# A change to a kernel

A Trainium2 kernel in raw Bass. Each change is traced through the code before it is run; then its result is given, and at the end why.

## The inputs

From the reference program:

~~~python
D_MODEL = 1024
BATCH = 1
SEQ = 256
DEPTH = 2
GRID_W = 64
CTX_LEN = 256
HEAD_DIM = 64
ROPE_THETA = 10000.0
NORM_EPS = 1e-6
NEG_INF = -1e30
A_HEADS = 8
A_KV_HEADS = 2
A_WINDOW = 128
A_BLOCK = 128
B_HEADS = 8
NA_ROWS = 8
NA_COLS = 16
NA_COL_BLOCK = 16
NA_BAND = 32
C_HEADS = 4
C_VDIM = 2 * HEAD_DIM
C_BLOCK = 128
PEER_HEADS = 8
PEER_KEYS = 128
PEER_TOPK = 16
PEER_QDIM = 256
N_EXPERTS = PEER_KEYS * PEER_KEYS
PEER_CHUNK = 128
A_Q_W = A_HEADS * HEAD_DIM
A_KV_W = A_KV_HEADS * HEAD_DIM
B_W = B_HEADS * HEAD_DIM
C_QK_W = C_HEADS * 2 * HEAD_DIM
C_V_W = C_HEADS * C_VDIM
IN_SPLITS = (A_Q_W, A_KV_W, A_KV_W, B_W, B_W, B_W, C_QK_W, C_QK_W, C_V_W, D_MODEL, D_MODEL, D_MODEL)
IN_W = 6912
kernel_name = "hybrid_dit_gqa_natten_diffattn_peer"
_drawn_inputs = setup_inputs
def setup_inputs(seed: int = 0) -> dict:
    key = jax.random.key(seed)
    ks = jax.random.split(key, 24)
    D = D_MODEL
    def nrm(k, shape, s):
        return jax.random.normal(k, shape, jnp.float32) * s
    return {
        "x": nrm(ks[0], (BATCH, SEQ, D), 1.0),
        "c": nrm(ks[1], (BATCH, D), 1.0),
        "ctx": nrm(ks[2], (BATCH, CTX_LEN, D), 1.0),
        "c_ctx": nrm(ks[3], (D,), 1.0),
        "w_mod": nrm(ks[4], (DEPTH, D, 6 * D), 0.5 * D ** -0.5),
        "b_mod": nrm(ks[5], (DEPTH, 6 * D), 0.01),
        "g_norm1": 1.0 + nrm(ks[6], (DEPTH, D), 0.05),
        "g_norm2": 1.0 + nrm(ks[7], (DEPTH, D), 0.05),
        "w_in": nrm(ks[8], (DEPTH, D, IN_W), D ** -0.5),
        "a_sink": nrm(ks[9], (DEPTH, A_HEADS), 0.5),
        "b_rpb": nrm(ks[10], (DEPTH, B_HEADS, 2 * NA_ROWS - 1, 2 * NA_COLS - 1), 0.1),
        "c_lambda": nrm(ks[11], (DEPTH, 4, HEAD_DIM), 0.1),
        "c_subln": 1.0 + nrm(ks[12], (DEPTH, C_V_W), 0.05),
        "w_branch_a": nrm(ks[13], (DEPTH, A_Q_W, D), A_Q_W ** -0.5),
        "w_branch_b": nrm(ks[14], (DEPTH, B_W, D), B_W ** -0.5),
        "w_branch_c": nrm(ks[15], (DEPTH, C_V_W, D), C_V_W ** -0.5),
        "w_out": nrm(ks[16], (DEPTH, D, D), D ** -0.5),
        "peer_wq": nrm(ks[17], (DEPTH, D, PEER_HEADS * PEER_QDIM), D ** -0.5),
        "peer_keys": nrm(ks[18], (DEPTH, PEER_HEADS, 2, PEER_KEYS, PEER_QDIM // 2), (PEER_QDIM // 2) ** -0.5),
        "peer_u": nrm(ks[19], (DEPTH, N_EXPERTS, D), D ** -0.5),
        "peer_v": nrm(ks[20], (DEPTH, N_EXPERTS, D), PEER_HEADS ** -0.5),
        "g_final": 1.0 + nrm(ks[21], (D,), 0.05),
    }
def setup_inputs(seed=0):
    import zlib
    import numpy as np
    out = dict(_drawn_inputs(seed))
    spreads = {}
    factors = {'b_mod': 3.599,
     'g_norm1': 3.926,
     'g_norm2': 2.738,
     'a_sink': 8.0,
     'b_rpb': 8.0,
     'c_lambda': 3.005,
     'c_subln': 4.996}
    for name, (base, spread) in spreads.items():
        noise = np.random.default_rng([zlib.crc32(name.encode()), seed]).standard_normal(out[name].shape)
        drawn = base * np.exp(spread * noise) if base else spread * noise
        out[name] = __import__('jax').numpy.asarray(drawn.astype(out[name].dtype))
    for name, factor in factors.items():
        out[name] = (out[name] * factor).astype(out[name].dtype)
    return out
~~~

## The kernel

This version passes the check below. Parts that the changes do not touch are left out, as marked.

~~~python
import math
from contextlib import ExitStack
import numpy as np
import concourse.bass as bass
from concourse import mybir
P = 128
D = 1024
DC = D // P
N_LAT = 256
N_CTX = 256
T = N_LAT + N_CTX
TT = T // P
DEPTH = 2
GRID_W = 64
HD = 64
KEYS = 128
PH = 8
TOPK = 16
HK = PH * TOPK
# ... lines 20 to 23 left out
RING = 4
BLOCKS = 16
PAIR = BLOCKS * P
MOD_UNITS = 6 * DC
MOD_PAIRS = MOD_UNITS // 2
# ... lines 29 to 38 stand in the diff
ROPED = [k for k, (name, _) in enumerate(UNITS) if name[0] != "b"]
UNIT_AT = {unit: k for k, unit in enumerate(UNITS)}
STREAMS = [[0, 1], [0]]
PASSES = [(0, 1), (0, 0), (1, 0)]
STEPS = [[(l, s, u, qt) for s in STREAMS[l] for u in range(12) for qt in range(2)] for l in range(DEPTH)]
STEP0 = [0, len(STEPS[0])]
BIASED = {}
for _l in range(DEPTH):
# ... lines 47 to 64 stand in the diff
C_COND = C_GF + DC
C_SINK = C_COND + 2 * DC
C_LAM = C_SINK + DEPTH * 8
C_ALL = C_LAM + DEPTH * 4 * HD
# ... lines 69 to 74 stand in the diff
    AX = mybir.AxisListType
    ctx = ExitStack()
    with ctx:
        def sb(name, shape, dt=fp32):
            return ctx.enter_context(nc.sbuf_tensor(name, shape, dt))
        def sem(name):
            return ctx.enter_context(nc.semaphore(name))
# ... lines 82 to 88 stand in the diff
        modc = sb("modc", [P, MOD_UNITS, 2])
        a1 = sb("a1", [P, DC, 2])
# ... lines 91 to 93 left out
        ps = ctx.enter_context(nc.psum_tensor("ps", [P, 8, 512], fp32))
        ident = const[:, K_IDENT:K_IDENT + P]
        ones = const[:, K_ONES:K_ONES + P]
        iota = const[:, K_IOTA:K_IOTA + P]
        rot = const[:, K_ROT:K_ROT + P]
        zero = const[:, K_ZERO:K_ZERO + P]
        cos = const[:, K_COS:K_COS + N_LAT]
# ... lines 101 to 106 stand in the diff
        vb = big[:, o + 512:o + 2560].rearrange("p (t c) -> p t c", t=TT)
        vc = big[:, o + 2560:o + 4608].rearrange("p (t c) -> p t c", t=TT)
# ... lines 109 to 118 left out
        sig = big[:, o + 2048:o + 3072].rearrange("p (b t) -> p b t", b=2)
        prodt = big[:, o + 3072:o + 4096].rearrange("p (b t) -> p b t", b=2)
# ... lines 121 to 126 stand in the diff
        sv = big[:, o:o + 256].rearrange("p (u k) -> p u k", u=16)
        si = big[:, o + 256:o + 512].bitcast(u32).rearrange("p (u k) -> p u k", u=16)
        sif = big[:, o + 512:o + 768].rearrange("p (u k) -> p u k", u=16)
# ... lines 130 to 135 left out
        hot = big[:, o + 4608:o + 6656].rearrange("p (h k i) -> p h k i", h=PH, k=TOPK)
# ... lines 137 to 158 stand in the diff
        lam_ready = sem("lam_ready")
# ... lines 160 to 164 left out
        h_ready = sem("h_ready")
# ... lines 166 to 187 left out
        x_ready = sem("x_ready")
# ... lines 189 to 201 stand in the diff
        w_ready = sem("w_ready")
# ... lines 203 to 209 left out
        def wait_pair(eng, p, i=0):
            eng.wait_ge(arrived[p % RING], i * 16 + 16 * (p // RING + 1))
        def block_of(p, b):
            q = p + b // BLOCKS
            return ring[:, q % RING, (b % BLOCKS) * P:(b % BLOCKS + 1) * P]
        def root_at(n=None, l=None, h=None):
            return (0, 5, 6, 7, 12, 13)[n] if n is not None else (1, 8)[l] + h
# ... lines 217 to 219 left out
        @block.sync
# ... lines 221 to 267 stand in the diff
                    m = n * DC + c
# ... lines 269 to 271 left out
            def proj(l):
                p0 = QKV_AT[l]
# ... lines 274 to 282 left out
                for k, (name, u) in enumerate(UNITS):
                    n = N_LAT if (l == DEPTH - 1 and name[1] == "q") else T
                    if k % 2 == 0:
                        wait_pair(pe, p0 + k // 2)
                    if k == 0:
                        pe.wait_ge(h_ready, (0 if l == 0 else 3) * DC + DC)
# ... lines 289 to 294 left out
                    if k % 2 == 1:
                        pe.wait_ge(proj_done, l * NU + k + 1)
                        pe.sem_inc(released, 1)
# ... lines 298 to 309 left out
                pe.sem_inc(released, 1)
                for w in range(2):
# ... lines 312 to 317 left out
                    for c in range(DC):
                        if c % 4 == 0:
                            wait_pair(pe, q0 + c // 4)
# ... lines 321 to 327 left out
                        if c == 3:
                            last.then_inc(released, 1)
# ... lines 330 to 392 left out
            def head_norm(l):
                n = T if len(STREAMS[l]) == 2 else N_LAT
                for h in range(4):
                    g = 4 * l + h
                    pe.wait_ge(cn_sq, g + 1)
                    mm(ps[:, h, 0:n], ones, sq[:, h % 2, 0:n], start=True, stop=True).then_inc(cn_sum, 1)
            def merge(l):
                n = T if len(STREAMS[l]) == 2 else N_LAT
                p0 = MERGE_AT[l]
                pe.wait_ge(cn_ready, 4 * (l + 1))
                b = 0
                for item in range(6 * DC):
# ... lines 405 to 409 left out
                    count = DC if item % 2 == 0 else 4
                    for c in range(count):
                        if b % BLOCKS == 0:
                            wait_pair(pe, p0 + b // BLOCKS)
                        src = h1[:, c, 0:n] if item % 2 == 0 else yt[:, 4 * branch + c, 0:n]
                        last = mm(ps[:, bank, 0:n], block_of(p0, b), src, start=(c == 0), stop=(c == count - 1))
                        b += 1
                        if b % BLOCKS == 0:
                            if c == count - 1:
                                last.then_inc(merge_done, 1)
                                pe.wait_ge(merge_done, g + 1)
                                pe.sem_inc(released, 1)
                            else:
                                last.then_inc(released, 1)
                        elif c == count - 1:
                            last.then_inc(merge_done, 1)
            def w_out(l):
                n = T if len(STREAMS[l]) == 2 else N_LAT
                p0 = WOUT_AT[l]
                pe.wait_ge(m_ready, DC * (l + 1))
                for j in range(DC):
                    if j % 2 == 0:
                        wait_pair(pe, p0 + j // 2)
# ... lines 433 to 435 left out
                    last.then_inc(wout_done, 1)
# ... lines 437 to 444 stand in the diff
                        wait_pair(pe, p0 + u // 2)
# ... lines 446 to 450 left out
                    last.then_inc(pq_done, 1)
# ... lines 452 to 481 stand in the diff
                            last = mm(ps[:, k, q * ROWS:(q + 1) * ROWS], hot_j[:, k, q, :], hot_i[:, k, q, :],
# ... lines 483 to 486 left out
                    with pe.Fori(1, 16) as i:
                        for k in range(2):
# ... lines 489 to 509 stand in the diff
                        expert_values(0, k - 1)
# ... lines 511 to 529 left out
            pe.wait_ge(inputs_in, 48)
# ... lines 531 to 538 stand in the diff
                merge(l)
# ... lines 540 to 546 left out
        def _(act):
# ... lines 548 to 550 left out
            def link(ins):
                order[0] += 1
                ins.then_inc(act_order, 1)
                act.wait_ge(act_order, order[0])
            def root(at, w):
                act.wait_ge(inverse_ready, at + 1)
                nc.scalar.activation(rstd[:, 0:w], rstd[:, 0:w], ACT.Sqrt).then_inc(root_ready, 1)
            def squares(n):
                need, c0, c1 = norm_x(n)
                if need:
                    act.wait_ge(x_ready, need)
                for c in range(DC):
                    m = n * DC + c
# ... lines 564 to 570 stand in the diff
                    for at, s in enumerate(streams):
                        o = dst[:, c, at * N_LAT:(at + 1) * N_LAT]
                        last = nc.scalar.activation(o, o, ACT.Identity, bias=modc[:, kind * DC + c, s:s + 1])
                    last.then_inc(h_ready, 1)
# ... lines 575 to 577 left out
            for l in range(DEPTH):
                streams = STREAMS[l]
                n = T if len(streams) == 2 else N_LAT
# ... lines 581 to 586 stand in the diff
                    act.wait_ge(proj_done, l * NU + k + 1)
# ... lines 588 to 634 left out
                for r, (pl, s) in enumerate(PASSES):
# ... lines 636 to 638 left out
                    shifts((1, 2, 4)[r], l, 3, [s], h2)
# ... lines 640 to 648 stand in the diff
                                             ACT.Copy).then_inc(pickt_copied, 1)
                    for half in range(HALVES):
                        g0 = (r * HALVES + half) * 32
                        n0 = (r * HALVES + half) * ROWS
                        def copy_gates(i, k):
                            act.wait_ge(hot_used, i * 2 + (g0 + k + 1))
                            nc.scalar.activation(gates[:, :, bass.ds(i * 16 + k * 8, 8)],
# ... lines 656 to 672 stand in the diff
                                             ACT.Copy).then_inc(acc_copied, 1)
            squares(5)
        @block.gpsimd
        def _(pool):
            for l in range(DEPTH):
                for a, b in BIASED.items():
# ... lines 679 to 683 left out
                    elif l > 0:
                        pool.wait_ge(h_ready, 3 * DC + DC)
# ... lines 686 to 691 stand in the diff
            order = [0]
            def link(ins):
                order[0] += 1
                ins.then_inc(dve_order, 1)
                dve.wait_ge(dve_order, order[0])
            def inverse_root(at, src, dst, count):
                link(v.tensor_scalar(dst, src, 1.0 / count, EPS, ALU.mult, ALU.add))
                v.reciprocal(dst, dst).then_inc(inverse_ready, 1)
                dve.wait_ge(root_ready, at + 1)
            def norm(n, gain, streams, dst):
                need, c0, c1 = norm_x(n)
                dve.wait_ge(sq_summed, (n + 1) * DC)
                inverse_root(root_at(n), ps[:, 0, 0:c1 - c0], rstd[:, 0:c1 - c0], D)
                for c in range(DC):
                    for at, s in enumerate(streams):
                        cols = slice(at * N_LAT, (at + 1) * N_LAT)
# ... lines 708 to 710 left out
            def modulation(l):
# ... lines 712 to 717 left out
                last.then_inc(lam_dots, 1)
# ... lines 719 to 727 stand in the diff
                    last = v.scalar_tensor_tensor(dst[:, :, :], modc[:, kind * DC:(kind + 1) * DC, :], 1.0,
                                                  small[:, base + gcol:base + gcol + DC].unsqueeze(2)
                                                  .to_broadcast([P, DC, 2]), ALU.add, ALU.mult)
                last.then_inc(mod_ready, 1)
                dve.wait_ge(mod_ready, l + 1)
# ... lines 733 to 747 left out
            def attention(l):
                steps = STEPS[l]
                sinks = small[:, C_SINK + 8 * l:C_SINK + 8 * (l + 1)]
                def maxima(i):
# ... lines 752 to 769 left out
                    v.tensor_scalar(st[:, 2:4], st[:, 0:2], -1.0, None, ALU.mult).then_inc(max_ready, 1)
                def normalise(i):
# ... lines 772 to 780 left out
                    if u < 8:
                        v.tensor_scalar(p0, p0, st[:, 8:9], None, ALU.mult)
                        v.tensor_scalar(p1, p1, st[:, 9:10], None, ALU.mult).then_inc(prob_ready, 1)
                    else:
                        link(v.tensor_scalar(p1, p1, st[:, 9:10], lam[:, 5:6], ALU.mult, ALU.mult))
                        v.scalar_tensor_tensor(p0, p0, st[:, 8:9], p1, ALU.mult, ALU.add).then_inc(prob_ready, 1)
# ... lines 787 to 810 left out
            def merge(l):
# ... lines 812 to 828 left out
                for j in range(DC):
                    dve.wait_ge(wout_done, DC * l + j + 1)
                    for at, s in enumerate(STREAMS[l]):
                        cols = slice(at * N_LAT, (at + 1) * N_LAT)
# ... lines 833 to 855 left out
            def picks_of(r, tt):
                for q in range(4):
# ... lines 858 to 864 stand in the diff
                link(v.tensor_tensor(cand.rearrange("p h (i j) -> p h i j", i=TOPK), first, second, ALU.add))
# ... lines 866 to 876 left out
                for w in range(2):
                    at = posf[:, w * HK:(w + 1) * HK].rearrange("p (h k) -> p h k", h=PH)
# ... lines 879 to 883 left out
                dve.wait_ge(topexp_ready, 2 * r + tt + 1)
                link(v.tensor_reduce(exs[:, 0:8], ex, AX.X, ALU.add))
                link(v.reciprocal(exs[:, 8:16], exs[:, 0:8]))
                v.tensor_tensor(picks[:, tt, 2, :].rearrange("p (h k) -> p h k", h=PH), ex,
# ... lines 888 to 927 stand in the diff
                    cols = slice(s * N_LAT, (s + 1) * N_LAT)
                    v.scalar_tensor_tensor(x[:, c, cols], ps[:, c // 2, o:o + N_LAT], modc[:, 5 * DC + c, s:s + 1],
                                           x[:, c, cols], ALU.mult, ALU.add).then_inc(x_ready, 1)
# ... lines 931 to 949 left out
def blocks(w):
# ... lines 951 to 967 stand in the diff
            out += [blocks(part[gate][:, cols]), blocks(branch[:, cols])]
# ... lines 969 to 976 stand in the diff
def bias_tiles(rpb):
# ... lines 978 to 1010 left out
def kernel(**inputs):
# ... lines 1012 to 1019 left out
        small += [columns(a["g_norm1"][l]), columns(a["g_norm2"][l]), columns(a["b_mod"][l]), columns(a["c_subln"][l])]
# ... lines 1021 to 1034 stand in the diff
    args = [nc.dram_tensor(name, m.shape, mybir.dt.from_np(m.dtype), kind="ExternalInput").ap()
            for name, m in arrays.items()]
# ... lines 1037 to 1041 left out
~~~

## The check

Each version is built for the chip and then run in the instruction-level simulator with its race detector on. The run must end, and the outputs must be finite and agree with the reference within bounds. A version can fail by a data race, a semaphore race, a deadlock, NaN or inf, wrong values, a read of memory that it has not written, or a refusal by the build. The simulator fills memory that was never written with NaN and refuses most reads of bytes that still belong to an earlier tile.

## Change 1, to the kernel above

~~~diff
--- before.py
+++ after.py
@@ -29,10 +29,10 @@
 QKV_PAIRS = 15
 MERGE_PAIRS = 18
 WOUT_PAIRS = 4
-PQ_PAIRS = 9
+WQ_PAIRS = 8
 HALVES = 2
 ROWS = KEYS // HALVES
-LAYER_PAIRS = MOD_PAIRS + QKV_PAIRS + MERGE_PAIRS + WOUT_PAIRS + PQ_PAIRS
+MOD_GROUPS = 6 * D // 512
 UNITS = ([("aq", u) for u in range(4)] + [("ak", 0)] + [("bq", u) for u in range(4)] + [("bk", u) for u in range(4)]
          + [("cq", u) for u in range(4)] + [("ck", u) for u in range(4)])
 NU = len(UNITS)
@@ -47,18 +47,40 @@
     for _n, (_, _s, _u, _q) in enumerate(STEPS[_l]):
         if _s == 0 and 4 <= _u < 8:
             BIASED[STEP0[_l] + _n] = len(BIASED)
-MOD_AT, QKV_AT, MERGE_AT, WOUT_AT, PQ_AT, UV_AT = [], [], [], {}, {}, {}
-_p = 0
-for _l in range(DEPTH):
-    MOD_AT.append(_p); _p += MOD_PAIRS
-    QKV_AT.append(_p); _p += QKV_PAIRS
-    MERGE_AT.append(_p); _p += MERGE_PAIRS
-    WOUT_AT[_l] = _p; _p += WOUT_PAIRS
-    for _r, (_pl, _ps) in enumerate(PASSES):
-        if _pl == _l:
-            PQ_AT[_r] = _p; _p += PQ_PAIRS
-            UV_AT[_r] = _p; _p += KEYS
-TOTAL_PAIRS = _p
+RUNS, QKV_AT, MERGE_AT, WOUT_AT, WQ_AT, KEYS_AT, UV_AT = [], [], [], [], [], [], []
+MOD_AT = [[], []]
+def _number():
+    at, dram = 0, 0
+    def run(count, experts=None, again=None):
+        nonlocal at, dram
+        RUNS.append((at, count, experts, dram if again is None else again))
+        at += count
+        if experts is None and again is None:
+            dram += count
+        return at - count
+    for half in range(2):
+        MOD_AT[0].append(run(MOD_PAIRS // 2))
+    for l in range(DEPTH):
+        QKV_AT.append(run(QKV_PAIRS))
+        MERGE_AT.append(run(MERGE_PAIRS))
+        WOUT_AT.append(run(WOUT_PAIRS))
+        first = dram
+        for n, stream in enumerate([1, 0] if l == 0 else [0]):
+            again = first if n else None
+            WQ_AT.append(run(WQ_PAIRS, again=again))
+            keys = [run(1, again=None if again is None else again + WQ_PAIRS)]
+            if l == 0 and n == 0:
+                MOD_AT[1].append(run(MOD_PAIRS // 2))
+                keys.append(run(1, again=first + WQ_PAIRS))
+                MOD_AT[1].append(run(MOD_PAIRS // 2))
+            KEYS_AT.append(keys)
+            UV_AT.append(run(KEYS, experts=l))
+    return at, dram
+TOTAL_PAIRS, DRAM_PAIRS = _number()
+def is_experts(p):
+    return any(at <= p < at + KEYS for at in UV_AT)
+def through(p):
+    return sum(is_experts(q) == is_experts(p) for q in range(p + 1))
 C_G1, C_G2, C_BMOD, C_SUBLN = 0, DC, 2 * DC, 2 * DC + MOD_UNITS
 C_LAYER = C_SUBLN + 4
 C_GF = DEPTH * C_LAYER
@@ -69,6 +91,7 @@
 K_IDENT, K_ONES, K_IOTA, K_ROT, K_ZERO, K_COS, K_SIN, K_MASK, K_ALL = 0, 128, 256, 384, 512, 640, 896, 1152, 1664
 def build(nc, x_in, small_in, const_in_dram, bias_in, stream_in, experts_in, out):
     fp32 = mybir.dt.float32
+    fp32r = mybir.dt.float32r
     u32 = mybir.dt.uint32
     ALU = mybir.AluOpType
     ACT = mybir.ActivationFunctionType
@@ -82,7 +105,6 @@
         x = sb("x", [P, DC, T])
         h2 = sb("h2", [P, DC, N_LAT])
         ring = sb("ring", [P, RING, PAIR])
-        big = sb("big", [P, 32768])
         small = sb("small", [P, C_ALL])
         const = sb("const", [P, K_ALL])
         cond = sb("cond", [P, DC, 2])
@@ -101,6 +123,9 @@
         sin = const[:, K_SIN:K_SIN + N_LAT]
         finite = const[:, K_COS:K_COS + 512]
         mask = const[:, K_MASK:K_MASK + 512].rearrange("p (q k) -> p q k", q=2)
+        mod_raw = sb("mod_raw", [P, MOD_UNITS, 2])
+        with nc.sbuf_tensor("att", [P, 31744], fp32) as big:
+            pass
         feat = big[:, 0:NU * T].rearrange("p (u t) -> p u t", u=NU)
         o = NU * T
         va = big[:, o:o + TT * 128].rearrange("p (t c) -> p t c", t=TT)
@@ -121,6 +146,18 @@
         o += 4096
         bias = big[:, o:o + 1024].rearrange("p (b m k) -> p b m k", b=2, m=2)
         mt = big[:, 0:DC * T].rearrange("p (c t) -> p c t", c=DC)
+        big = sb("gate_region", [P, ROWS * N_LAT])
+        pickt = sb("pickt", [P, 3, N_LAT])
+        hots = sb("hots", [P, 3072])
+        wfull = sb("wfull", [P, 2, N_LAT])
+        u_hi = sb("u_hi", [P, 2, D], fp32r)
+        u_lo = sb("u_lo", [P, 2, D], fp32r)
+        v_hi = sb("v_hi", [P, 2, D], fp32r)
+        v_lo = sb("v_lo", [P, 2, D], fp32r)
+        h_hi = sb("h_hi", [P, DC, N_LAT], fp32r)
+        h_lo = sb("h_lo", [P, DC, N_LAT], fp32r)
+        w_hi = sb("w_hi", [P, 2, N_LAT], fp32r)
+        w_lo = sb("w_lo", [P, 2, N_LAT], fp32r)
         gates = big[:, 0:ROWS * N_LAT].rearrange("p (i t) -> p i t", i=ROWS)
         pq = big[:, 0:16 * N_LAT].rearrange("p (u t) -> p u t", u=16)
         o = 16 * N_LAT
@@ -137,22 +174,19 @@
         ex = big[:, o + 6656:o + 6784].rearrange("p (h k) -> p h k", h=PH)
         exs = big[:, o + 6784:o + 6800]
         picks = big[:, o + 6912:o + 7680].rearrange("p (b w k) -> p b w k", b=2, w=3)
-        o = ROWS * N_LAT
-        pickt = big[:, o:o + 768].rearrange("p (w t) -> p w t", w=3)
-        o += 768
-        hot_i = big[:, o:o + 1024].rearrange("p (b q i) -> p b q i", b=2, q=8)
-        o += 1024
-        hot_j = big[:, o:o + 2048].rearrange("p (b q j) -> p b q j", b=2, q=8)
-        o += 2048
-        wts = big[:, o:o + 512].rearrange("p (b t) -> p b t", b=2)
-        o += 512
-        accs = big[:, o:o + 2048].rearrange("p (b d) -> p b d", b=2)
+        hot_i = hots[:, 0:1024].rearrange("p (b q i) -> p b q i", b=2, q=8)
+        hot_j = hots[:, 1024:3072].rearrange("p (b q j) -> p b q j", b=2, q=8)
+        mod_rows = hots[0:2, :]
+        accs = hots[:, 0:2048].rearrange("p (b d) -> p b d", b=2)
         arrived = [sem(f"arrived{i}") for i in range(RING)]
         released = sem("released")
         inputs_in = sem("inputs_in")
         bias_arrived = [sem(f"bias_arrived{i}") for i in range(2)]
         cond_ready = sem("cond_ready")
-        mod_units_done = sem("mod_units_done")
+        mod_group_done = sem("mod_group_done")
+        mod_row_copied = sem("mod_row_copied")
+        mod_cols_done = sem("mod_cols_done")
+        mod_cols_copied = sem("mod_cols_copied")
         mod_ready = sem("mod_ready")
         lam_dots = sem("lam_dots")
         lam_exps = sem("lam_exps")
@@ -189,13 +223,25 @@
         pq_done = sem("pq_done")
         pq_copied = sem("pq_copied")
         keys_done = sem("keys_done")
+        picks_found = sem("picks_found")
         topd_ready = sem("topd_ready")
         topexp_ready = sem("topexp_ready")
         picks_ready = sem("picks_ready")
         pickt_done = sem("pickt_done")
         pickt_copied = sem("pickt_copied")
-        hot_ready = sem("hot_ready")
+        hot_j_ready = sem("hot_j_ready")
+        hot_i_equal = sem("hot_i_equal")
+        hot_i_ready = sem("hot_i_ready")
         hot_used = sem("hot_used")
+        h_hi_ready = sem("h_hi_ready")
+        h_lo_ready = sem("h_lo_ready")
+        u_hi_ready = sem("u_hi_ready")
+        u_lo_ready = sem("u_lo_ready")
+        v_hi_ready = sem("v_hi_ready")
+        v_lo_ready = sem("v_lo_ready")
+        w_full_ready = sem("w_full_ready")
+        w_hi_ready = sem("w_hi_ready")
+        values_done = sem("values_done")
         gates_copied = sem("gates_copied")
         s_done = sem("s_done")
         gelu_done = sem("gelu_done")
@@ -221,47 +267,51 @@
         def _(sp):
             sp.dma_start(small[:, :], small_in).then_inc(inputs_in, 16)
             def load(p, src, i=0):
-                if p >= RING or not isinstance(i, int):
-                    sp.wait_ge(released, i * RING + (p - RING + 1))
+                if p >= RING:
+                    held = p - RING
+                    sp.wait_ge(v_lo_ready if is_experts(held) else released, i * RING + through(held))
                 sp.dma_start(ring[:, p % RING, :], src).then_inc(arrived[p % RING], 16)
-            def load_run(p, count, src):
+            for p, count, experts, first in RUNS:
+                def src(k):
+                    return stream_in[first + k, :, :] if experts is None else experts_in[experts, k, :, :]
                 for k in range(min(count, RING)):
                     load(p + k, src(k))
                 rounds = count // RING
                 if rounds > 1:
-                    with sp.Fori(1, rounds) as i:
+                    with sp.Fori(0, rounds - 1) as i:
                         for k in range(RING):
-                            load(p + k, src(i * RING + k), i)
+                            load(p + RING + k, src(i * RING + RING + k), i)
                 for k in range(max(rounds, 1) * RING, count):
                     load(p + k, src(k))
-            for l in range(DEPTH):
-                def weights(first):
-                    return lambda k: stream_in[l, k + first, :, :]
-                head = MOD_PAIRS + QKV_PAIRS + MERGE_PAIRS + WOUT_PAIRS
-                load_run(MOD_AT[l], head, weights(0))
-                for r, (pl, s) in enumerate(PASSES):
-                    if pl == l:
-                        load_run(PQ_AT[r], PQ_PAIRS, weights(head))
-                        load_run(UV_AT[r], KEYS, lambda k: experts_in[l, k, :, :])
             sp.wait_ge(out_ready, 1)
             sp.dma_start(out, h2[:, :, :]).then_inc(out_stored, 16)
             sp.wait_ge(out_stored, 16)
         @block.tensor
         def _(pe):
             mm = nc.tensor.matmul
-            def mod(l):
-                p0 = MOD_AT[l]
-                with pe.Fori(0, MOD_PAIRS // RING) as i:
-                    for k in range(RING):
-                        wait_pair(pe, p0 + k, i)
-                        for u in range(2):
-                            for c in range(DC):
-                                last = mm(ps[:, 7, bass.ds(i * (4 * RING) + (4 * k + 2 * u), 2)],
-                                          block_of(p0 + k, u * DC + c), cond[:, c, :],
-                                          start=(c == 0), stop=(c == DC - 1))
-                            if u == 0:
-                                last.then_inc(mod_units_done, 1)
-                        last.then_inc(released, 1)
+            def mod(l, half, banks):
+                p0 = MOD_AT[l][half]
+                done = (2 * l + half) * (MOD_GROUPS // 2)
+                for g in range(MOD_GROUPS // 2):
+                    if g >= 2:
+                        pe.wait_ge(mod_row_copied, done + g - 1)
+                    for c in range(DC):
+                        q = p0 + 2 * g + c // 4
+                        if c % 4 == 0:
+                            wait_pair(pe, q)
+                        last = mm(ps[0:2, banks[g % 2], :], cond[:, c, :],
+                                  ring[:, q % RING, (c % 4) * 512:(c % 4 + 1) * 512],
+                                  start=(c == 0), stop=(c == DC - 1))
+                        if c == 3:
+                            last.then_inc(released, 1)
+                    last.then_inc(mod_group_done, 1)
+                    pe.wait_ge(mod_group_done, done + g + 1)
+                    pe.sem_inc(released, 1)
+                pe.wait_ge(mod_row_copied, done + MOD_GROUPS // 2)
+                for u in range(MOD_UNITS // 2):
+                    last = nc.tensor.transpose(ps[:, banks[0], 2 * u:2 * u + 2], mod_rows[:, u * P:(u + 1) * P],
+                                               ident[0:2, 0:2])
+                last.then_inc(mod_cols_done, 1)
             def sums(n):
                 _, c0, c1 = norm_x(n)
                 for c in range(DC):
@@ -437,8 +487,15 @@
                     if j % 2 == 1:
                         pe.wait_ge(wout_done, DC * l + j + 1)
                         pe.sem_inc(released, 1)
+            def key_scores(r, tt, p):
+                wait_pair(pe, p)
+                for u in range(16):
+                    last = mm(ps[:, 4 * (1 - tt) + u // 4, (u % 4) * P:(u % 4 + 1) * P],
+                              pq[:, u, tt * P:(tt + 1) * P], block_of(p, u), start=True, stop=True)
+                    if u % 4 == 3:
+                        last.then_inc(keys_done, 1)
             def peer(r):
-                p0 = PQ_AT[r]
+                p0 = WQ_AT[r]
                 pe.wait_ge(h_ready, (1, 2, 4)[r] * DC + DC)
                 for u in range(16):
                     if u % 2 == 0:
@@ -452,30 +509,34 @@
                     if u % 2 == 1:
                         pe.wait_ge(pq_done, 16 * r + u + 1)
                         pe.sem_inc(released, 1)
-                wait_pair(pe, p0 + 8)
                 pe.wait_ge(pq_copied, 16 * (r + 1))
-                for tt in range(2):
-                    for u in range(16):
-                        last = mm(ps[:, 4 * (1 - tt) + u // 4, (u % 4) * P:(u % 4 + 1) * P],
-                                  pq[:, u, tt * P:(tt + 1) * P], block_of(p0 + 8, u), start=True, stop=True)
-                        if u % 4 == 3:
-                            last.then_inc(keys_done, 1)
+                key_scores(r, 0, KEYS_AT[r][0])
+                if len(KEYS_AT[r]) == 2:
+                    pe.wait_ge(keys_done, 8 * r + 4)
+                    pe.sem_inc(released, 1)
+                    mod(1, 0, (0, 1))
+                    pe.wait_ge(mod_cols_copied, 3)
+                key_scores(r, 1, KEYS_AT[r][-1])
                 pe.wait_ge(keys_done, 8 * (r + 1))
                 pe.sem_inc(released, 1)
+                if len(KEYS_AT[r]) == 2:
+                    pe.wait_ge(picks_found, 2 * r + 1)
+                    mod(1, 1, (5, 6))
                 for tt in range(2):
                     pe.wait_ge(picks_ready, 2 * r + tt + 1)
                     for w in range(3):
                         last = nc.tensor.transpose(ps[:, 4 * (1 - tt), w * P:(w + 1) * P], picks[:, tt, w, :], ident)
                     last.then_inc(pickt_done, 1)
                 pe.wait_ge(pickt_copied, 2 * (r + 1))
+                pe.wait_ge(h_lo_ready, r + 1)
                 for b in range(4):
                     mm(ps[:, 4 + b, :], zero, finite, start=True, stop=False)
                 for half in range(HALVES):
                     g0 = (r * HALVES + half) * 32
                     n0 = (r * HALVES + half) * ROWS
-                    q0 = UV_AT[r] + half * ROWS
                     def gate_group(i, k):
-                        pe.wait_ge(hot_ready, i * 2 + (g0 + k + 1))
+                        pe.wait_ge(hot_j_ready, i * 2 + (g0 + k + 1))
+                        pe.wait_ge(hot_i_ready, i * 2 + (g0 + k + 1))
                         if not isinstance(i, int) or g0 + k >= 2:
                             pe.wait_ge(gates_copied, i * 2 + (g0 + k - 1))
                         for q in range(8):
@@ -489,21 +550,26 @@
                             gate_group(i, k)
                     pe.wait_ge(gates_copied, g0 + 32)
                     def expert_scores(i, k):
-                        wait_pair(pe, q0 + k, i)
+                        pe.wait_ge(u_lo_ready, i * 4 + (n0 + k + 1))
                         if not isinstance(i, int) or n0 + k >= 4:
-                            pe.wait_ge(w_ready, i * 4 + (n0 + k - 3))
+                            pe.wait_ge(w_full_ready, i * 4 + (n0 + k - 3))
                         for c in range(DC):
-                            last = mm(ps[:, k, 0:N_LAT], block_of(q0 + k, c), h2[:, c, :],
-                                      start=(c == 0), stop=(c == DC - 1))
+                            cols = slice(c * P, (c + 1) * P)
+                            mm(ps[:, k, 0:N_LAT], u_hi[:, k % 2, cols], h_hi[:, c, :], start=(c == 0), stop=False)
+                            mm(ps[:, k, 0:N_LAT], u_hi[:, k % 2, cols], h_lo[:, c, :], start=False, stop=False)
+                            last = mm(ps[:, k, 0:N_LAT], u_lo[:, k % 2, cols], h_hi[:, c, :],
+                                      start=False, stop=(c == DC - 1))
                         last.then_inc(s_done, 1)
                     def expert_values(i, k):
+                        pe.wait_ge(v_lo_ready, i * 4 + (n0 + k + 1))
                         pe.wait_ge(w_ready, i * 4 + (n0 + k + 1))
                         for tt in range(2):
-                            for d in range(2):
-                                last = mm(ps[:, 4 + 2 * tt + d, :], wts[:, k % 2, tt * P:(tt + 1) * P],
-                                          ring[:, (q0 + k) % RING, D + 512 * d:D + 512 * (d + 1)],
-                                          start=False, stop=False)
-                        last.then_inc(released, 1)
+                            toks = slice(tt * P, (tt + 1) * P)
+                            for w, v in ((w_hi, v_hi), (w_hi, v_lo), (w_lo, v_hi)):
+                                for d in range(2):
+                                    last = mm(ps[:, 4 + 2 * tt + d, :], w[:, k % 2, toks],
+                                              v[:, k % 2, 512 * d:512 * (d + 1)], start=False, stop=False)
+                        last.then_inc(values_done, 1)
                     expert_scores(0, 0)
                     for k in range(1, 4):
                         expert_scores(0, k)
@@ -531,8 +597,11 @@
             pe.wait_ge(cond_ready, 1)
             n = 0
             for l in range(DEPTH):
-                mod(l)
                 sums((0, 3)[l])
+                if l == 0:
+                    mod(0, 0, (6, 7))
+                    pe.wait_ge(mod_cols_copied, 1)
+                    mod(0, 1, (6, 7))
                 proj(l)
                 attention(l)
                 head_norm(l)
@@ -564,7 +633,23 @@
                     if m >= 2:
                         act.wait_ge(sq_summed, m - 1)
                     nc.scalar.activation(sq[:, c % 2, 0:c1 - c0], x[:, c, c0:c1], ACT.Square).then_inc(sq_ready, 1)
-                root(root_at(n), c1 - c0)
+                if n:
+                    root(root_at(n), c1 - c0)
+            def mod_half(l, half, banks):
+                done = (2 * l + half) * (MOD_GROUPS // 2)
+                for g in range(MOD_GROUPS // 2):
+                    act.wait_ge(mod_group_done, done + g + 1)
+                    if g == 0 and done:
+                        act.wait_ge(mod_cols_done, 2 * l + half)
+                    nc.scalar.activation(mod_rows[:, g * 512:(g + 1) * 512], ps[0:2, banks[g % 2], :], ACT.Copy)\
+                        .then_inc(mod_row_copied, 1)
+                act.wait_ge(mod_cols_done, 2 * l + half + 1)
+                first = half * MOD_UNITS // 2
+                if l and half == 0:
+                    act.wait_ge(mod_ready, l)
+                nc.scalar.activation(mod_raw[:, first:first + MOD_UNITS // 2, :],
+                                     ps[:, banks[0], 0:MOD_UNITS].rearrange("p (u s) -> p u s", s=2),
+                                     ACT.Copy).then_inc(mod_cols_copied, 1)
             def shifts(n, l, kind, streams, dst):
                 for c in range(DC):
                     act.wait_ge(scaled, n * DC + c + 1)
@@ -581,6 +666,10 @@
                 act.wait_ge(lam_dots, l + 1)
                 nc.scalar.activation(lam[:, 2:4], lam[:, 0:2], ACT.Exp).then_inc(lam_exps, 1)
                 squares((0, 3)[l])
+                if l == 0:
+                    mod_half(0, 0, (6, 7))
+                    mod_half(0, 1, (6, 7))
+                    root(root_at(0), T)
                 shifts((0, 3)[l], l, 0, [0, 1], h1)
                 for k, (name, u) in enumerate(UNITS):
                     w = N_LAT if (l == DEPTH - 1 and name[1] == "q") else T
@@ -640,9 +729,33 @@
                     for u in range(16):
                         act.wait_ge(pq_done, 16 * r + u + 1)
                         nc.scalar.activation(pq[:, u, :], ps[:, u % 4, 0:N_LAT], ACT.Copy).then_inc(pq_copied, 1)
-                    for tt in range(2):
+                    act.wait_ge(h_ready, (1, 2, 4)[r] * DC + DC)
+                    nc.scalar.activation(h_hi[:, :, :], h2[:, :, :], ACT.Copy).then_inc(h_hi_ready, 1)
+                    def split_u(i, m):
+                        wait_pair(act, UV_AT[r] + m, i)
+                        if not isinstance(i, int) or i * 4 + r * KEYS + m >= 2:
+                            act.wait_ge(s_done, i * 4 + (r * KEYS + m - 1))
+                        nc.scalar.activation(u_hi[:, m % 2, :], ring[:, (UV_AT[r] + m) % RING, 0:D], ACT.Copy)\
+                            .then_inc(u_hi_ready, 1)
+                    def split_v(i, m):
+                        if not isinstance(i, int) or i * 4 + r * KEYS + m >= 2:
+                            act.wait_ge(values_done, i * 4 + (r * KEYS + m - 1))
+                        nc.scalar.activation(v_hi[:, m % 2, :], ring[:, (UV_AT[r] + m) % RING, D:2 * D], ACT.Copy)\
+                            .then_inc(v_hi_ready, 1)
+                    def pick_exps(tt):
                         act.wait_ge(topd_ready, 2 * r + tt + 1)
                         nc.scalar.activation(ex, tv, ACT.Exp).then_inc(topexp_ready, 1)
+                    if len(KEYS_AT[r]) == 2:
+                        mod_half(1, 0, (0, 1))
+                        pick_exps(0)
+                        mod_half(1, 1, (5, 6))
+                    split_u(0, 0)
+                    split_u(0, 1)
+                    split_v(0, 0)
+                    if len(KEYS_AT[r]) == 1:
+                        pick_exps(0)
+                    pick_exps(1)
+                    for tt in range(2):
                         act.wait_ge(pickt_done, 2 * r + tt + 1)
                         nc.scalar.activation(pickt[:, :, tt * P:(tt + 1) * P],
                                              ps[:, 4 * (1 - tt), 0:3 * P].rearrange("p (w t) -> p w t", w=3),
@@ -656,17 +769,26 @@
                                                  ps[:, k, :].rearrange("p (q i) -> p i q", q=8),
                                                  ACT.Copy).then_inc(gates_copied, 1)
                         if half:
-                            act.wait_ge(w_ready, n0)
+                            act.wait_ge(w_full_ready, n0)
                         for k in range(2):
                             copy_gates(0, k)
                         with act.Fori(1, 16) as i:
                             for k in range(2):
                                 copy_gates(i, k)
-                        with act.Fori(0, ROWS // 4) as i:
+                        def tile(i, k, left=KEYS):
+                            act.wait_ge(s_done, i * 4 + (n0 + k + 1))
+                            nc.scalar.activation(ps[:, k, 0:N_LAT], ps[:, k, 0:N_LAT], ACT.Gelu)\
+                                .then_inc(gelu_done, 1)
+                            m = half * ROWS + k
+                            if left > 2:
+                                split_u(i, m + 2)
+                            if left > 1:
+                                split_v(i, m + 1)
+                        with act.Fori(0, ROWS // 4 - 1) as i:
                             for k in range(4):
-                                act.wait_ge(s_done, i * 4 + (n0 + k + 1))
-                                nc.scalar.activation(ps[:, k, 0:N_LAT], ps[:, k, 0:N_LAT], ACT.Gelu)\
-                                    .then_inc(gelu_done, 1)
+                                tile(i, k)
+                        for k in range(4):
+                            tile(ROWS // 4 - 1, k, 4 - k if half == HALVES - 1 else KEYS)
                     act.wait_ge(acc_done, r + 1)
                     for b in range(4):
                         nc.scalar.activation(accs[:, b // 2, (b % 2) * 512:(b % 2 + 1) * 512], ps[:, 4 + b, :],
@@ -686,6 +808,20 @@
                     u = b % 8
                     pool.dma_start(bias[:, b % 2, :, :], bias_in[l, u // 2, u % 2, :, :, :])\
                         .then_inc(bias_arrived[b % 2], 16)
+                for r, (pl, s) in enumerate(PASSES):
+                    if pl != l:
+                        continue
+                    for half in range(HALVES):
+                        g0 = (r * HALVES + half) * 32
+                        def weigh(i, k):
+                            pool.wait_ge(hot_i_equal, i * 2 + (g0 + k + 1))
+                            gate = pickt[:, 2, bass.ds(i * 16 + k * 8, 8)]
+                            nc.gpsimd.tensor_tensor(hot_i[:, k, :, :], hot_i[:, k, :, :],
+                                                    gate.unsqueeze(2).to_broadcast([P, 8, ROWS]), ALU.mult)\
+                                .then_inc(hot_i_ready, 1)
+                        with pool.Fori(0, 16) as i:
+                            for k in range(2):
+                                weigh(i, k)
         @block.vector
         def _(dve):
             v = nc.vector
@@ -719,9 +855,8 @@
                 dve.wait_ge(lam_exps, l + 1)
                 link(v.tensor_tensor(lam[:, 4:5], lam[:, 3:4], lam[:, 2:3], ALU.subtract))
                 v.tensor_scalar(lam[:, 5:6], lam[:, 4:5], -LAM_INIT[l], None, ALU.add).then_inc(lam_ready, 1)
-                dve.wait_ge(mod_units_done, MOD_PAIRS * (l + 1))
-                dve.wait_ge(released, MOD_AT[l] + MOD_PAIRS)
-                link(v.tensor_tensor(modc[:, :, :], ps[:, 7, 0:2 * MOD_UNITS].rearrange("p (u s) -> p u s", s=2),
+                dve.wait_ge(mod_cols_copied, 2 * (l + 1))
+                link(v.tensor_tensor(modc[:, :, :], mod_raw[:, :, :],
                                      small[:, base + C_BMOD:base + C_BMOD + MOD_UNITS].unsqueeze(2)
                                      .to_broadcast([P, MOD_UNITS, 2]), ALU.add))
                 for kind, gcol, dst in ((1, C_G1, a1), (4, C_G2, a2)):
@@ -858,7 +993,7 @@
                     dve.wait_ge(keys_done, 8 * r + 4 * tt + q + 1)
                 srcs = [ps[:, 4 * (1 - tt) + u // 4, (u % 4) * P:(u % 4 + 1) * P] for u in range(16)]
                 top16(srcs, [sv[:, u, :] for u in range(16)], [si[:, u, :] for u in range(16)])
-                v.tensor_copy(sif, si)
+                v.tensor_copy(sif, si).then_inc(picks_found, 1)
                 sides = sv.rearrange("p (h w) k -> p h w k", w=2)
                 first = sides[:, :, 0, :].unsqueeze(3).to_broadcast([P, PH, TOPK, TOPK])
                 second = sides[:, :, 1, :].unsqueeze(2).to_broadcast([P, PH, TOPK, TOPK])
@@ -888,40 +1023,66 @@
                                 exs[:, 8:16].unsqueeze(2).to_broadcast([P, PH, TOPK]), ALU.mult)\
                     .then_inc(picks_ready, 1)
             def peer(r, l, s):
+                dve.wait_ge(h_hi_ready, r + 1)
+                v.tensor_tensor(h_lo[:, :, :], h2[:, :, :], h_hi[:, :, :], ALU.subtract).then_inc(h_lo_ready, 1)
+                def split_u(i, m):
+                    dve.wait_ge(u_hi_ready, i * 4 + (r * KEYS + m + 1))
+                    v.tensor_tensor(u_lo[:, m % 2, :], ring[:, (UV_AT[r] + m) % RING, 0:D], u_hi[:, m % 2, :],
+                                    ALU.subtract).then_inc(u_lo_ready, 1)
+                def split_v(i, m):
+                    dve.wait_ge(v_hi_ready, i * 4 + (r * KEYS + m + 1))
+                    v.tensor_tensor(v_lo[:, m % 2, :], ring[:, (UV_AT[r] + m) % RING, D:2 * D], v_hi[:, m % 2, :],
+                                    ALU.subtract).then_inc(v_lo_ready, 1)
                 for tt in range(2):
                     picks_of(r, tt)
+                split_u(0, 0)
+                split_u(0, 1)
+                split_v(0, 0)
                 dve.wait_ge(pickt_copied, 2 * (r + 1))
                 for half in range(HALVES):
                     g0 = (r * HALVES + half) * 32
                     n0 = (r * HALVES + half) * ROWS
-                    q0 = UV_AT[r] + half * ROWS
                     def rows(i, k):
                         if not isinstance(i, int) or g0 + k >= 2:
                             dve.wait_ge(hot_used, i * 2 + (g0 + k - 1))
-                        for q in range(8):
-                            t = i * 16 + (k * 8 + q)
-                            v.tensor_scalar(hot_j[:, k, q, :], iota, pickt[:, 1, bass.ds(t, 1)], None, ALU.is_equal)
-                            last = v.tensor_scalar(hot_i[:, k, q, :], iota[:, half * ROWS:(half + 1) * ROWS],
-                                                   pickt[:, 0, bass.ds(t, 1)], pickt[:, 2, bass.ds(t, 1)],
-                                                   ALU.is_equal, ALU.mult)
-                        last.then_inc(hot_ready, 1)
+                        toks = bass.ds(i * 16 + k * 8, 8)
+                        v.tensor_tensor(hot_i[:, k, :, :],
+                                        iota[:, half * ROWS:(half + 1) * ROWS].unsqueeze(1).to_broadcast([P, 8, ROWS]),
+                                        pickt[:, 0, toks].unsqueeze(2).to_broadcast([P, 8, ROWS]),
+                                        ALU.is_equal).then_inc(hot_i_equal, 1)
+                        v.tensor_tensor(hot_j[:, k, :, :], iota.unsqueeze(1).to_broadcast([P, 8, KEYS]),
+                                        pickt[:, 1, toks].unsqueeze(2).to_broadcast([P, 8, KEYS]),
+                                        ALU.is_equal).then_inc(hot_j_ready, 1)
                     for k in range(2):
                         rows(0, k)
                     with dve.Fori(1, 16) as i:
                         for k in range(2):
                             rows(i, k)
                     dve.wait_ge(gates_copied, g0 + 32)
-                    def weigh(i, k):
-                        dve.wait_ge(gelu_done, i * 4 + (n0 + k + 1))
-                        if not isinstance(i, int) or k >= 2:
-                            dve.wait_ge(released, i * 4 + (q0 + k - 1))
-                        v.tensor_tensor(wts[:, k % 2, :], ps[:, k, 0:N_LAT], gates[:, i * 4 + k, :], ALU.mult)\
+                    def tile(i, k, left=KEYS):
+                        n = n0 + k
+                        dve.wait_ge(gelu_done, i * 4 + (n + 1))
+                        v.tensor_tensor(wfull[:, k % 2, :], ps[:, k, 0:N_LAT], gates[:, i * 4 + k, :], ALU.mult)\
+                            .then_inc(w_full_ready, 1)
+                        if not isinstance(i, int) or i * 4 + n >= 2:
+                            dve.wait_ge(values_done, i * 4 + (n - 1))
+                        dve.wait_ge(w_full_ready, i * 4 + (n + 1))
+                        v.tensor_copy(w_hi[:, k % 2, :], wfull[:, k % 2, :]).then_inc(w_hi_ready, 1)
+                        dve.wait_ge(w_hi_ready, i * 4 + (n + 1))
+                        v.tensor_tensor(w_lo[:, k % 2, :], wfull[:, k % 2, :], w_hi[:, k % 2, :], ALU.subtract)\
                             .then_inc(w_ready, 1)
+                        m = half * ROWS + k
+                        if left > 2:
+                            split_u(i, m + 2)
+                        if left > 1:
+                            split_v(i, m + 1)
                     for k in range(4):
-                        weigh(0, k)
-                    with dve.Fori(1, ROWS // 4) as i:
+                        tile(0, k)
+                    with dve.Fori(1, ROWS // 4 - 1) as i:
                         for k in range(4):
-                            weigh(i, k)
+                            tile(i, k)
+                    for k in range(4):
+                        tile(ROWS // 4 - 1, k, 4 - k if half == HALVES - 1 else KEYS)
                 for c in range(DC):
                     dve.wait_ge(outt_done, DC // 2 * r + c // 2 + 1)
                     o = (c % 2) * 256
@@ -951,17 +1112,22 @@
     return w.reshape(-1, P, P).transpose(1, 0, 2)
 def head_order():
     return np.concatenate([np.arange(h * HD, (h + 1) * HD) for u in range(4) for h in (u, u + 4)])
-def weight_stream(w_mod, w_in, wa, wb, wc, w_out, wq, keys):
+def wide(w):
+    n = w.shape[1] // 512
+    return w.reshape(DC, P, n, 4, P).transpose(1, 2, 0, 3, 4).reshape(P, n * DC * 4, P)
+def pairs(parts):
+    whole = np.concatenate(parts, axis=1)
+    return whole.reshape(P, -1, BLOCKS * P).transpose(1, 0, 2)
+def weight_stream(w_in, wa, wb, wc, w_out, wq, keys):
     at = np.concatenate([[0], np.cumsum(IN_SPLITS)])
     part = [w_in[:, at[i]:at[i + 1]] for i in range(len(IN_SPLITS))]
     part[0] = part[0][:, head_order()]
     wa = wa[head_order(), :]
-    out = [blocks(w_mod[:, u * P:(u + 1) * P]) for u in range(MOD_UNITS)]
     which = {"aq": 0, "ak": 1, "bq": 3, "bk": 4, "cq": 6, "ck": 7}
-    out += [blocks(part[which[name]][:, u * P:(u + 1) * P]) for name, u in UNITS]
+    out = [blocks(part[which[name]][:, u * P:(u + 1) * P]) for name, u in UNITS]
     out.append(blocks(part[2]))
     for i in (5, 8):
-        out.append(part[i].reshape(DC, P, 4, P).transpose(1, 0, 2, 3).reshape(P, 4 * DC, P))
+        out.append(wide(part[i]))
     for j in range(DC):
         cols = slice(j * P, (j + 1) * P)
         for gate, branch in ((9, wa), (10, wb), (11, wc)):
@@ -969,8 +1135,7 @@
     out += [blocks(w_out[:, j * P:(j + 1) * P]) for j in range(DC)]
     out += [blocks(wq[:, u * P:(u + 1) * P]) for u in range(16)]
     out.append(keys.reshape(16, KEYS, P).transpose(2, 0, 1))
-    whole = np.concatenate(out, axis=1)
-    return np.ascontiguousarray(whole.reshape(P, -1, BLOCKS * P).transpose(1, 0, 2))
+    return pairs(out)
 def expert_pairs(u, v):
     ut = u.reshape(DEPTH, KEYS, KEYS, DC, P).transpose(0, 1, 4, 3, 2).reshape(DEPTH, KEYS, P, D)
     return np.concatenate([ut, v.reshape(DEPTH, KEYS, KEYS, D)], axis=3)
@@ -1021,14 +1186,17 @@
     small += [columns(a["g_final"]), np.stack([columns(a["c"][0]), columns(a["c_ctx"])], axis=2).reshape(P, 2 * DC)]
     sinks = a["a_sink"].reshape(DEPTH, 2, 4).transpose(0, 2, 1).reshape(1, DEPTH * 8)
     small += [np.repeat(sinks, P, axis=0), np.repeat(a["c_lambda"].reshape(1, -1), P, axis=0)]
+    mods = [pairs([wide(w)]) for w in a["w_mod"]]
+    layers = [weight_stream(*[a[n][l] for n in (
+        "w_in", "w_branch_a", "w_branch_b", "w_branch_c", "w_out", "peer_wq", "peer_keys")]) for l in range(DEPTH)]
+    stream = np.concatenate([mods[0], layers[0], mods[1], layers[1]], axis=0)
+    assert stream.shape[0] == DRAM_PAIRS
     arrays = {
         "x_in": x,
         "small_in": np.ascontiguousarray(np.concatenate(small, axis=1)),
         "const_in": constants(),
         "bias_in": bias_tiles(a["b_rpb"]),
-        "stream_in": np.stack([weight_stream(*[a[n][l] for n in (
-            "w_mod", "w_in", "w_branch_a", "w_branch_b", "w_branch_c", "w_out", "peer_wq", "peer_keys")])
-            for l in range(DEPTH)]),
+        "stream_in": stream,
         "experts_in": expert_pairs(a["peer_u"], a["peer_v"]),
     }
     nc = bacc.Bacc("TRN2", target_bir_lowering=False, num_devices=1)
~~~

### Trace

1. The diff in order.
 - Constants: `PQ_PAIRS` becomes `WQ_PAIRS = 8`; `MOD_GROUPS = 12`.
 - `_number()` builds `RUNS`, `MOD_AT`, `KEYS_AT`, `UV_AT`; `through(p)` gives release counts.
 - Buffers: `mod_raw` is added; `att` is allocated and freed, and `gate_region`, `pickt`, `hots`, `wfull` and the fp32r hi/lo buffers follow over it.
 - SP loads wait on `released` or `v_lo_ready`.
 - PE: `mod` by halves in row form, `key_scores`, three-term fp32r products, `values_done`.
 - ACT: `mod_half`, `split_u`, `split_v`, `h_hi`, a later `root(0)`.
 - Pool: `weigh` multiplies `hot_i` in place.
 - DVE: `h_lo`, `u_lo`, `v_lo`, broadcast one-hots, `tile`.
 - Host: `wide`, `pairs`, a flat `stream_in`.

2. Stream numbering. In DRAM, mod 0 takes 0-23, QKV 24-38, merge 39-56, wout 57-60, so `first = 61`. WQ is 61-68, keys 69, and mod 1 is 70-93. The second keys load uses `again=first + WQ_PAIRS` = 69, and pass 1 uses 61 and 69. Layer 1 starts at 94 and ends at 140. The host gives 24 + 46 + 24 + 46 = 140, with 46 = 15+18+4+8+1. They agree.

3. Does a ring slot get reloaded early? `load(p)` waits for the count of the class of `p-4`. Within a run, trip i asks `i*4 + through(p+k)` for held pair `p+k+4i`, of the same run. Every weight pair raises `released` once: in `mod`, at c=3 and after `mod_group_done`. Every expert pair raises `v_lo_ready` once. When v_lo of m completes, the ACT read for v_hi has finished (`v_hi_ready`), and u_lo of m came earlier on the in-order DVE queue. A count-1 run loads once and its tail range(4,1) is empty. Both closed.

4. Layout of the mod weights. `wide` gives P, n, DC, 4, P; one pair holds four c of 512 columns. PE reads `(c % 4) * 512` of pair `p0 + 2*g + c // 4`. Six groups use 12 pairs and fill 3072 columns of `mod_rows`, exactly the width of `hots`. The 24 transposes of [2,128] fill columns 0-47, which ACT copies as 24x2. Operands are one bank each, base partition 0. Legal.

5. Banks in `mod`. Group g>=2 waits for `mod_row_copied` done+g-1, that is the copy of g-2, from the same bank. Transposes into `banks[0]` wait for all six copies. Layer 0 half 1 waits for `mod_cols_copied` 1. In pass 0, half 0 uses banks 0, 1 while DVE reads tt=0 scores in 4-7; the tt=1 scores enter 0-3 after `mod_cols_copied` 3. Half 1 uses 5, 6 after `picks_found` 1, whose `sif` copy stands behind top16 in the DVE queue. The later zeroing of bank 5 waits `pickt_copied` 2, behind the ACT column copy. No collision.

6. `mod_rows` reuse: half 1 of layer 0 waits `mod_cols_done` 1, layer 1 waits 2 and 3. `mod_raw` for layer 1 waits `mod_ready` 1, after the DVE has read it. One-hots overwrite `hots` only after `pickt_copied`, past `mod_cols_done` 4. DVE reads `mod_raw` after `mod_cols_copied` 2 or 4, when both halves are written.

7. Cycle in pass 0? ACT: mod half 0, exps(0), mod half 1, splits, exps(1). PE half 1 needs `picks_found`, raised before `topd_ready`, so its start does not need ACT exps; the ACT copies it needs later stand behind exps(0), which waits only for `topd_ready` from the DVE. Expert loads need releases of half 1 pairs, which PE gives. For later passes UV pairs 0 and 1 need only WQ releases. `root(0)` now follows both halves, which DVE also needs before `norm`; no cycle.

8. Aliasing of `att`. It spans 126976 bytes from the same base. Offsets: gate 0-65536, pickt to 68608, hots to 80896, wfull to 82944, u/v to 115712, h_hi to 123904, h_lo to 132096. Layer 0's mod rows precede `norm(0)`, since modulation gates it. Peer writers follow w_out. Layer 1's bias DMA waits `h_ready` 32, which counts n=0, passes 0 and 1, and n=3, so pass 1's PE reads are done. The DVE x updates wait `outt_done` before norm 3. The exact places of h1 and yt are left out, but these phase waits hold for any place.

9. Space in bytes. x 16384, h2 8192, ring 32768, small 2752, const 6656, cond 64, modc 384, a1 64: 67264. mod_raw 384. After `att` is freed: 65536+3072+12288+2048+32768+16384+4096 = 136192. Sum 203840. The Trainium skill's SBUF page leaves about 208 KiB, so about 9,000 remain for lines 91-93. Suppose these hold a2 64, sq 4096 and rstd 2048: 210048, with about 2,800 left. Those lines are left out; the printed total fits.

10. Splits. u_hi of m waits `s_done` m-1, so PE tile m-2 has read both u_hi and u_lo; u_lo follows u_hi. v waits `values_done` m-1 likewise. Pass 1, m=0: s_done 127 is tile 126, the last user of slot 0. Middle trip i=7, k=2 of pass 0: m+2 = 4 and 4·7, pair 32, waits s_done 31. Last half, k=1 splits u 127, k=2 splits v 127, k=3 none; totals are 128 each.

11. Cycle in the tile loop? PE runs scores(n), values(n-1), scores(n+1). ACT tile n then splits v(n+1), waiting `values_done` n, tile n-1, which needs w(n-1) and v_lo(n-1), given by DVE tiles n-1 and n-2. Scores(n+1) needs u_lo(n+1) from DVE tile n-1 and w_full of n-3. All point backward. At the half boundary, PE's values(63) needs only DVE tile 63, then gates follow.

12. DVE tile: w_hi waits w_full, w_lo waits w_hi, and both wait `values_done` n-1 before reusing the slot. These meet the Trainium skill's warning on same-engine reads after writes. wfull's next writer two tiles on stands behind the completed later waits. Closed.

13. Pool in place: `weigh` waits `hot_i_equal`, PE waits `hot_i_ready` and `hot_j_ready`, DVE rewrites after `hot_used`. Pool touches SBUF only; pickt is complete because DVE waited `pickt_copied`. Core k reads its own partitions. Gates in half 1 wait `w_full_ready` n0, after all reads.

14. Precision and legality: both matmul operands are fp32r tensors, each written by an ACT or DVE instruction with an fp32r output, so rounding occurs there. hi·hi + hi·lo + lo·hi drops only lo·lo. Scores start once in bank k, values accumulate on banks 4-7 zeroed by the matmuls of `zero` with `start=True`; groups share no bank. The Trainium skill does not say how fp32r rounds.

15. Weighing: no fault found. The riskiest new access is the reload of an expert slot read by two engines, closed by `v_lo_ready` behind `v_hi_ready`. Remaining doubt lies in the omitted small buffers and fp32r rules. A pass is forecast.

Verdict before the run: it passes the check (chance of passing: 77 in 100).

### Result

The version passed the check.

## Why change 1 passed

A near version failed with a data race:

~~~text
RaceCondition: Single-core race (core 0)
WRITE(v_hi) without proper synchronization with prior op READ(v_hi) which is DVE instruction #1144, but this WRITE is only synchronized with DVE instructions through #1143.
Prior Instruction I-10976 : DVE TensorTensor wait:S[v_hi_ready]>=R[DVE_tmp_10952] out=[dt.float32r@v_lo_set+1024:[[2048, 128], [1, 1024]]] in=[dt.float32@ring_set+5120:[[8192, 128], [1, 1024]], dt.float32r@v_hi_set+1024:[[2048, 128], [1, 1024]]] op=AluOpType.subtract  update:S[v_lo_ready]++1
[cut]
~~~

From that version to this one:

~~~diff
--- before.py
+++ after.py
@@ -734,10 +734,10 @@
                     def split_u(i, m):
                         wait_pair(act, UV_AT[r] + m, i)
-                        if not isinstance(i, int) or r * KEYS + m >= 2:
+                        if not isinstance(i, int) or i * 4 + r * KEYS + m >= 2:
                             act.wait_ge(s_done, i * 4 + (r * KEYS + m - 1))
                         nc.scalar.activation(u_hi[:, m % 2, :], ring[:, (UV_AT[r] + m) % RING, 0:D], ACT.Copy)\
                             .then_inc(u_hi_ready, 1)
                     def split_v(i, m):
-                        if not isinstance(i, int) or r * KEYS + m >= 2:
+                        if not isinstance(i, int) or i * 4 + r * KEYS + m >= 2:
                             act.wait_ge(values_done, i * 4 + (r * KEYS + m - 1))
                         nc.scalar.activation(v_hi[:, m % 2, :], ring[:, (UV_AT[r] + m) % RING, D:2 * D], ACT.Copy)\
@@ -1065,5 +1065,5 @@
                         v.tensor_tensor(wfull[:, k % 2, :], ps[:, k, 0:N_LAT], gates[:, i * 4 + k, :], ALU.mult)\
                             .then_inc(w_full_ready, 1)
-                        if not isinstance(i, int) or n >= 2:
+                        if not isinstance(i, int) or i * 4 + n >= 2:
                             dve.wait_ge(values_done, i * 4 + (n - 1))
                         dve.wait_ge(w_full_ready, i * 4 + (n + 1))
~~~

The easiest place to break was reuse of a `v_hi` slot in the peeled last trip of a half. `tile(ROWS // 4 - 1, k)` passes `i` as the int 15. For `r` = 0, half 0, k = 0, it calls `split_v(15, 1)`, which is expert pair 15·4 + 1 = 61 in slot 1.

The near version's guard, `r * KEYS + m >= 2`, sees 0 + 1 and skips the wait. ACT may then overwrite slot 1 while DVE still subtracts pair 59. The message fits: the DVE read is at `v_hi_set+1024`, slot 1. Its ring operand, `ring_set+5120`, is 2·2048 + 1024, the v half of ring slot 2. `UV_AT[0]` is 95, and (95 + 59) % 4 = 2. The message names neither the pair nor the ACT instruction, so pair 59 is likely.

Here `i * 4 + r * KEYS + m >= 2` gives 61, so ACT waits `values_done` 60. PE raises that after the values of tile 59, which waited `v_lo_ready` 60, raised by the DVE read. The `split_u` guard never differed in effect: its peeled `m` starts at 2.

The rule comes from the code and the message: a skip guard that is called with a constant `i` above 0 should use the whole tile number, `i` included.

The trace in hindsight. The forecast was right. Steps 10 and 11 decided it: slot reuse is covered by `values_done`, and the tile loop has no cycle. Step 10 recounts correctly (pair 32 waits 31; pass 1 starts at 127), but it never put `i` = 15, `m` = 1 into the guard, the one trip where the near version broke. Step 15 named ring reload rather than `v_hi` reuse as the riskiest access.

Step 2 is false in "ends at 140": layer 1 occupies DRAM pairs 94 to 139, and 140 is the count.

Step 9 rested on guessed sizes for left-out buffers, and step 8 on phase waits, since the places of h1 and yt are left out. The build and run settle, for the checker, the space doubt and the fp32r doubt of step 14; the chip was not run.

To carry over. When the last trips of a hardware loop are peeled into calls with a constant `i`, evaluate each first-use guard with the full index, `i * 4` included, at the smallest `m` of the first pass.
